# A change to a kernel

A Trainium2 kernel in raw Bass. Each change is traced through the code before it is run; then its result is given, and at the end why.

## The inputs

From the reference program:

~~~python
D_MODEL = 1024
BATCH = 1
SEQ = 512
DEPTH = 1
PLE_DIM = 256
ATTN_WIDTH = D_MODEL // 2
DIFF_HEADS = 4
DIFF_HEAD_DIM = ATTN_WIDTH // DIFF_HEADS // 2
CONV_WIDTH = D_MODEL // 2
CONV_KERNEL = 31
N_EXPERTS = 32
TOP_K = 4
EXPERT_FF = D_MODEL
SWIGLU_ALPHA = 1.702
SWIGLU_LIMIT = 7.0
Q_BLOCK = 128
MOE_BLOCK = 128
EPS = 1e-5
IN_COLS = 3 * ATTN_WIDTH + 2 * CONV_WIDTH + 2 * D_MODEL
kernel_name = "hybrid_diffattn_conformer_moe_ple"
_drawn_inputs = setup_inputs
def setup_inputs(seed: int = 0) -> dict:
    key = jax.random.key(seed)
    ks = iter(jax.random.split(key, 32))
    def nrm(shape, fan_in):
        return jax.random.normal(next(ks), shape, jnp.float32) * (fan_in ** -0.5)
    def gain(shape):
        return 1.0 + 0.02 * jax.random.normal(next(ks), shape, jnp.float32)
    def small(shape, s=0.02):
        return s * jax.random.normal(next(ks), shape, jnp.float32)
    L, D, E, F = DEPTH, D_MODEL, N_EXPERTS, EXPERT_FF
    return {
        "x": jax.random.normal(next(ks), (BATCH, SEQ, D), jnp.float32),
        "p": jax.random.normal(next(ks), (DEPTH, BATCH, SEQ, PLE_DIM), jnp.float32),
        "g_mix": gain((L, D)),
        "w_in": nrm((L, D, IN_COLS), D),
        "lambda_q1": small((L, DIFF_HEAD_DIM), 0.1),
        "lambda_k1": small((L, DIFF_HEAD_DIM), 0.1),
        "lambda_q2": small((L, DIFF_HEAD_DIM), 0.1),
        "lambda_k2": small((L, DIFF_HEAD_DIM), 0.1),
        "g_subln": gain((L, 2 * DIFF_HEAD_DIM)),
        "w_attn_out": nrm((L, ATTN_WIDTH, D), ATTN_WIDTH),
        "w_dw": nrm((L, CONV_KERNEL, CONV_WIDTH), CONV_KERNEL),
        "b_dw": small((L, CONV_WIDTH)),
        "g_conv_ln": gain((L, CONV_WIDTH)),
        "b_conv_ln": small((L, CONV_WIDTH)),
        "w_conv_out": nrm((L, CONV_WIDTH, D), CONV_WIDTH),
        "w_o": nrm((L, D, D), D),
        "g_ffn": gain((L, D)),
        "w_router": nrm((L, D, E), D),
        "b_router": small((L, E), 0.01),
        "w_gate_up": nrm((L, E, D, 2 * F), D),
        "b_gate_up": small((L, E, 2 * F)),
        "w_down": nrm((L, E, F, D), F),
        "b_down": small((L, E, D)),
        "w_ple": nrm((L, PLE_DIM, D), PLE_DIM),
        "g_ple": gain((L, D)),
        "w_ple_gate": nrm((L, D, D), D),
        "g_final": gain((D,)),
    }
def setup_inputs(seed=0):
    import zlib
    import numpy as np
    out = dict(_drawn_inputs(seed))
    spreads = {}
    factors = {'b_conv_ln': 3.356,
     'b_gate_up': 6.061,
     'b_down': 6.936,
     'g_ple': 131.88,
     'g_final': 22.187,
     'g_conv_ln': 2.7,
     'g_subln': 2.771}
    for name, (base, spread) in spreads.items():
        noise = np.random.default_rng([zlib.crc32(name.encode()), seed]).standard_normal(out[name].shape)
        drawn = base * np.exp(spread * noise) if base else spread * noise
        out[name] = __import__('jax').numpy.asarray(drawn.astype(out[name].dtype))
    for name, factor in factors.items():
        out[name] = (out[name] * factor).astype(out[name].dtype)
    return out
~~~

## The kernel

This version passes the check below. Parts that the changes do not touch are left out, as marked.

~~~python
from contextlib import ExitStack
# ... lines 2 to 7 stand in the diff
ACT = mybir.ActivationFunctionType
AX_X = mybir.AxisListType.X
P = 128
BANK = 512
EPS = 1e-5
NEG = -1e30
SLOTS = 6
BT = P
def trunk_layer(nc, x, p, g_mix, w_in, lambda_q1, lambda_k1, lambda_q2, lambda_k2, g_subln,
# ... lines 17 to 19 left out
    S, D = x.shape[1], x.shape[2]
    AW = w_attn_out.shape[1]
    CW = w_conv_out.shape[1]
    PLE = p.shape[3]
    E = w_router.shape[2]
    F = w_down.shape[2]
    TAPS = w_dw.shape[1]
    HD = g_subln.shape[1]
    H = AW // HD
    QD = HD // 2
    TOP = 4
    TB = S // P
    KD = D // P
    FT = F // P
    CT = CW // P
    PAD = TAPS - 1
    ZW = S + PAD + 2
    MAXB = S * TOP // BT + E
# ... lines 38 to 43 stand in the diff
    out_t = out.rearrange("a (t q) d -> q (a t) d", q=P)
    u_rows = nc.dram_tensor("u_rows", (S, D), F32, kind="Internal").ap()
    sum_rows = nc.dram_tensor("sum_rows", (S + BT, D), F32, kind="Internal").ap()
# ... lines 47 to 60 left out
    uses = [len([i for i in range(len(dense)) if i % SLOTS == s]) for s in range(SLOTS)]
    with ExitStack() as ctx:
        def sb(name, shape, dt=F32):
            return ctx.enter_context(nc.sbuf_tensor(name, shape, dt))
        def sem(name):
            return ctx.enter_context(nc.semaphore(name))
# ... lines 67 to 77 stand in the diff
        uT = UT[:, :].rearrange("p (k s) -> p k s", k=KD)
# ... lines 79 to 85 stand in the diff
        pple = R1[:, :].rearrange("p (t d) -> p t d", t=TB)
        v_sb = R2[:, 0:2048].rearrange("p (t n) -> p t n", t=TB)
        z = R2[:, 2048:2048 + CT * ZW].rearrange("p (t s) -> p t s", t=CT)
        C0 = 2048 + CT * ZW
        conv = R2[:, C0:C0 + 2048].rearrange("p (t s) -> p t s", t=CT)
        u_tok = R2[:, 0:4096].rearrange("p (t d) -> p t d", t=TB)
        ex = R4[:, 0:2048].rearrange("p (b c k) -> p b c k", b=2, c=2)
        a_T = R4[:, 2048:3072].rearrange("p (b s) -> p b s", b=2)
        sg = R4[:, 3072:5120].rearrange("p (t s) -> p t s", t=4)
        junk = R4[:, 0:D]
# ... lines 96 to 106 stand in the diff
            q0 += n
            return R2[:, q0 - n:q0]
        lg = rt(TB * E).rearrange("p (t e) -> p t e", t=TB)
# ... lines 110 to 115 left out
        oh_j = UT[:, 0:16 * BT].rearrange("p (t k j) -> p t k j", t=TB, k=TOP)
        oh_r = R2[:, 0:16 * 3 * MAXB].rearrange("p (t k a b) -> p t k a b", t=TB, k=TOP, a=3)
        ident = sb("ident", [P, P])
        ones = sb("ones", [P, P])
        before = sb("before", [P, P])
        cmask = sb("cmask", [P, P])
        iota = sb("iota", [P, BT])
        tokid = sb("tokid", [P, TB])
# ... lines 124 to 131 stand in the diff
        rs = sb("rs", [P, TB])
        rr = sb("rr", [P, TB])
        oss = sb("oss", [P, TB, H])
# ... lines 135 to 166 left out
        from_tab = sb("from_tab", [BT, MAXB], I32)
        to_tab = sb("to_tab", [BT, MAXB], I32)
        from_c = sb("from_c", [BT, 1], I32)
        to_c = sb("to_c", [BT, 1], I32)
        gate_c = sb("gate_c", [BT, 1])
# ... lines 172 to 176 left out
        ring_in = [sem(f"ring_in{s}") for s in range(SLOTS)]
# ... lines 178 to 188 left out
        setup_out = sem("setup_out")
# ... lines 190 to 239 left out
        ple_out = sem("ple_out")
        u_stored = sem("u_stored")
        sum_stored = sem("sum_stored")
# ... lines 243 to 250 stand in the diff
        sig_ready = sem("sig_ready")
# ... lines 252 to 258 stand in the diff
        h2_in = sem("h2_in")
        pg = sem("pg")
        pg_sig = sem("pg_sig")
# ... lines 262 to 268 stand in the diff
                      "ple": (ple_mm, 8)}
        block = ctx.enter_context(nc.Block())
        def slot_of(name):
# ... lines 272 to 278 left out
        GUC, DNC = 4, 2
# ... lines 280 to 286 left out
        def chunk_slot(c):
            return flat(ring[:, c, :], 8 if c < GUC else 4)
        @block.sync
        def _(sp):
            sp.dma_start(x_sb, x_t).then_inc(x_in, 16)
            for i, (name, src) in enumerate(dense):
                if i >= SLOTS:
                    sp.wait_ge(*multiplied[dense[i - SLOTS][0]])
                k = src.shape[1]
                n = k * src.shape[2]
                sp.dma_start(flat(slot_of(name)[:, 0:n], k), src).then_inc(ring_in[i % SLOTS], 16)
                if name == "wo1":
                    sp.wait_ge(branch, KD)
                    sp.dma_start(x_sb, x_t).then_inc(x_again, 16)
                if name == "ple":
                    sp.dma_start(p_sb, p_t).then_inc(p_in, 16)
            for c in range(SLOTS):
                lies = max(i for i in range(len(dense)) if i % SLOTS == c)
                sp.wait_ge(*multiplied[dense[lies][0]])
                sp.dma_start(chunk_slot(c), expert_chunk(0, c)).then_inc(ring_in[c], 16)
            sp.wait_ge(tables, 1)
            with sp.Fori(1, E) as e:
# ... lines 309 to 321 stand in the diff
            for t in range(TB):
                sp.wait_ge(out_ready, t + 1)
                sp.dma_start(out_t[:, t, :], u_tok[:, t, :]).then_inc(out_stored, 16)
            sp.wait_ge(out_stored, 16 * TB)
        @block.gpsimd
        def _(pool):
            n = 0
            def link(ins):
                nonlocal n
                n += 1
                ins.then_inc(pool_step, 1)
                pool.wait_ge(pool_step, n)
# ... lines 334 to 355 left out
            nc.gpsimd.dma_start(sum_rows[S:S + BT, :], y_sb).then_inc(sum_stored, 16)
            pool.wait_ge(sum_stored, 16)
            pool.wait_ge(base_ready, 2 * TB)
            nc.gpsimd.dma_start(sum_rows[0:S, :].rearrange("(t q) d -> q t d", q=P), x_sb)\
                .then_inc(sum_stored, 16)
            pool.wait_ge(u_stored, 16)
            pool.wait_ge(tables, 1)
            total = pool.value_load(starti[0:1, E:E + 1], min_val=1, max_val=MAXB - 1)
            link(nc.gpsimd.tensor_copy(from_c[:, :], from_tab[:, 0:1]))
# ... lines 365 to 385 stand in the diff
                                             in_=y_sb, in_offset=None, compute_op=ALU.add)\
                    .then_inc(scattered, 16)
                pool.wait_ge(scattered, (b + 1) * 16)
                nc.gpsimd.sem_inc(y_free, 1)
            pool.wait_ge(gathered, (total + 1) * 16)
        @block.scalar
        def _(act):
            n = 0
            def link(ins):
                nonlocal n
                n += 1
                ins.then_inc(act_step, 1)
                act.wait_ge(act_step, n)
            def row(v):
                return v.rearrange("(a n) -> a n", a=1) if len(v.shape) == 1 else v
            def load(dst, src):
                act.dma_start(dst, src).then_inc(small_in, 16)
            act.dma_start(gB[0][:, :], g_mix.to_broadcast([P, D])).then_inc(gains_in[0], 16)
            act.dma_start(gB[1][:, :], g_ffn.to_broadcast([P, D])).then_inc(gains_in[1], 16)
            load(R1[0:TAPS, 0:512], w_dw.rearrange("l j c -> (l j) c"))
# ... lines 406 to 412 stand in the diff
            load(b_rt[:, :], b_router.to_broadcast([P, E]))
            load(w_rt[:, :, :], w_router.rearrange("l (k q) e -> q (l k) e", q=P))
            act.wait_ge(consts, 9)
# ... lines 416 to 418 left out
            nc.scalar.activation(rs[:, :], ss[:, :], ACT.Sqrt, bias=epsc[:, 0:1], scale=1.0 / D)\
                .then_inc(roots, 1)
            for t in range(TB):
                for h in range(2):
                    act.wait_ge(turned, 2 * t + h + 1)
                    nc.scalar.activation(uT[:, 4 * h:4 * h + 4, t * P:(t + 1) * P],
                                         ps[:, 4 + (2 * t + h) % 4, :].rearrange("p (k s) -> p k s", k=4),
                                         ACT.Copy).then_inc(turned_out, 1)
            act.wait_ge(zpad0, 1)
            for i in range(20):
# ... lines 429 to 431 left out
                if j == 0:
                    ins = nc.scalar.activation(z[:, t, PAD:PAD + S], src, ACT.Copy)
                elif j == 1:
# ... lines 435 to 441 stand in the diff
                    ins = nc.scalar.activation(kT[:, t, :], src, ACT.Copy)
                else:
                    ins = nc.scalar.activation(v_sb[:, t, :], src, ACT.Copy)
                ins.then_inc(proj_out, 1)
            nc.scalar.activation(lame[:, :], lam2[:, :], ACT.Exp).then_inc(lam_exp, 1)
            def exps(i):
# ... lines 448 to 451 left out
                for c in range(2):
                    nc.scalar.activation(ex[:, i % 2, c, 0:w], ps[:, 4 + 2 * (i % 2) + c, 0:w], ACT.Exp,
                                         bias=nmx[:, i % 2, c:c + 1],
                                         accum_out=den[:, i % 2, c:c + 1]).then_inc(exped, 1)
            def turned_a(i):
# ... lines 457 to 460 left out
                nc.scalar.activation(a_T[:, i % 2, 0:w], ps[:, i % 2, 0:w], ACT.Copy).then_inc(a_out, 1)
            def results(i):
                h, t = i // TB, i % TB
                act.wait_ge(pv, i + 1)
                nc.scalar.activation(o_tok[:, t, h * HD:(h + 1) * HD], ps[:, 2, (i % 4) * P:(i % 4 + 1) * P],
                                     ACT.Copy).then_inc(o_cp, 1)
# ... lines 467 to 478 left out
            act.wait_ge(conv_c, CT)
# ... lines 480 to 485 left out
            nc.scalar.activation(ors[:, :, :], oss[:, :, :], ACT.Sqrt, bias=epsc[:, 1:2],
                                 scale=1.0 / (HD * (1.0 - LAM_INIT) ** 2)).then_inc(o_root, 1)
            for t in range(CT):
                act.wait_ge(conv_n, t + 1)
                nc.scalar.activation(sg[:, t, :], conv[:, t, :], ACT.Sigmoid,
                                     bias=cvec[:, t, TAPS + 2:TAPS + 3],
                                     scale=cvec[:, t, TAPS + 1:TAPS + 2]).then_inc(conv_ready, 1)
            for h in range(H):
                act.wait_ge(o_turned, h + 1)
                nc.scalar.activation(o_T[:, h, :], ps[:, h, :], ACT.Copy).then_inc(o_out, 1)
# ... lines 496 to 503 left out
            act.wait_ge(m_ready, KD)
            for t in range(TB):
                act.wait_ge(h1_half, 2 * t + 2)
                link(nc.scalar.activation(junk, x_sb[:, t, :], ACT.Square, accum_out=ss[:, t:t + 1]))
                nc.scalar.activation(rs[:, t:t + 1], ss[:, t:t + 1], ACT.Sqrt, bias=epsc[:, 0:1],
                                     scale=1.0 / D).then_inc(roots, 1)
                for h in range(2):
                    act.wait_ge(turned, 8 + 2 * t + h + 1)
                    nc.scalar.activation(uT[:, 4 * h:4 * h + 4, t * P:(t + 1) * P],
                                         ps[:, 4 + (2 * t + h) % 4, :].rearrange("p (k s) -> p k s", k=4),
                                         ACT.Copy).then_inc(turned_out, 1)
            act.dma_start(gB[0][:, :], g_ple.to_broadcast([P, D])).then_inc(gains_in[0], 16)
# ... lines 516 to 521 stand in the diff
                act.wait_ge(ptr, k + 1)
                nc.scalar.activation(pT[:, k, :], ps[:, 2 + k, :], ACT.Copy).then_inc(pT_out, 1)
            for i in range(2 * TB):
                act.wait_ge(ple_mm, i + 1)
                nc.scalar.activation(pple[:, i // 2, (i % 2) * 512:(i % 2 + 1) * 512], ps[:, 4 + i % 2, :],
                                     ACT.Copy).then_inc(ple_out, 1)
# ... lines 528 to 550 stand in the diff
                link(nc.scalar.activation(junk, x_sb[:, t, :], ACT.Square, accum_out=ss[:, t:t + 1]))
            nc.scalar.activation(rs[:, :], ss[:, :], ACT.Sqrt, bias=epsc[:, 0:1], scale=1.0 / D)\
                .then_inc(roots, 1)
            for t in range(TB):
                for h in range(2):
                    act.wait_ge(turned, 16 + 2 * t + h + 1)
                    nc.scalar.activation(uT[:, 4 * h:4 * h + 4, t * P:(t + 1) * P],
                                         ps[:, 4 + (2 * t + h) % 4, :].rearrange("p (k s) -> p k s", k=4),
                                         ACT.Copy).then_inc(turned_out, 1)
            for i in range(2 * TB):
# ... lines 561 to 563 left out
                nc.scalar.activation(sg[:, i % 4, :], ps[:, i % 4, :], ACT.Sigmoid).then_inc(pg_sig, 1)
            for t in range(TB):
                act.wait_ge(h3_half, 2 * t + 2)
                link(nc.scalar.activation(junk, x_sb[:, t, :], ACT.Square, accum_out=ss[:, t:t + 1]))
                nc.scalar.activation(rs[:, t:t + 1], ss[:, t:t + 1], ACT.Sqrt, bias=epsc[:, 0:1],
                                     scale=1.0 / D).then_inc(roots, 1)
        @block.vector
        def _(dve):
            n = 0
            def link(ins):
                nonlocal n
                n += 1
                ins.then_inc(dve_step, 1)
                dve.wait_ge(dve_step, n)
            def norm(src, dst, g):
                for t in range(TB):
                    nc.vector.scalar_tensor_tensor(dst[:, t, :], src[:, t, :], rr[:, t:t + 1], g[:, :],
                                                   ALU.mult, ALU.mult).then_inc(normed, 1)
            dve.wait_ge(roots, 1)
            dve.wait_ge(gains_in[0], 16)
            link(nc.vector.reciprocal(rr[:, :], rs[:, :]))
            norm(x_sb, x_sb, gB[0])
# ... lines 586 to 593 stand in the diff
            for t in range(CT):
# ... lines 595 to 601 stand in the diff
                                        cvec[:, t, TAPS:TAPS + 1], ALU.mult, ALU.add).then_inc(conv_tap, 1)
            with dve.Fori(1, TAPS) as j:
                for t in range(CT):
                    dve.wait_ge(conv_tap, j * CT + (t + 1 - CT))
                    nc.vector.scalar_tensor_tensor(conv[:, t, :], z[:, t, bass.ds(j, S)],
                                                   cvec[:, t, bass.ds(j, 1)], conv[:, t, :],
                                                   ALU.mult, ALU.add).then_inc(conv_tap, 1)
            dve.wait_ge(conv_tap, TAPS * CT)
# ... lines 610 to 623 left out
            def mix(i):
# ... lines 625 to 630 left out
                nc.vector.scalar_tensor_tensor(ex[:, b, 0, 0:w], ex[:, b, 1, 0:w], nrl[:, b:b + 1],
                                               ex[:, b, 0, 0:w], ALU.mult, ALU.add).then_inc(mixed, 1)
# ... lines 633 to 646 left out
            for t in range(CT):
                nc.vector.tensor_tensor(conv[:, t, :], conv[:, t, :], ex[:, 0, 1, :], ALU.mult).then_inc(conv_n, 1)
# ... lines 649 to 655 left out
            for t in range(CT):
# ... lines 657 to 659 left out
                nc.vector.tensor_tensor(conv[:, t, :], conv[:, t, :], sg[:, t, :], ALU.mult).then_inc(conv_out, 1)
            for k in range(KD):
# ... lines 662 to 666 left out
                nc.vector.tensor_tensor(mT[:, k, :], mT[:, k, :], sg[:, k % 2, :], ALU.add).then_inc(m_ready, 1)
            dve.wait_ge(x_again, 16)
            dve.wait_ge(gains_in[1], 16)
            for t in range(TB):
                for h in range(2):
# ... lines 672 to 674 left out
                    nc.vector.tensor_tensor(xs, xs, ps[:, i % 4, :], ALU.add).then_inc(h1_half, 1)
                dve.wait_ge(roots, 1 + t + 1)
                link(nc.vector.reciprocal(rr[:, t:t + 1], rs[:, t:t + 1]))
                nc.vector.scalar_tensor_tensor(u_tok[:, t, :], x_sb[:, t, :], rr[:, t:t + 1], gB[1][:, :],
                                               ALU.mult, ALU.mult).then_inc(normed, 1)
# ... lines 680 to 732 left out
            link(nc.vector.tensor_tensor(oh_j.rearrange("p t k j -> p (t k) j"),
                                         iota[:, :].unsqueeze(1).to_broadcast([P, nj, BT]),
                                         slf[:, 0, :].unsqueeze(2).to_broadcast([P, nj, BT]), ALU.is_equal))
            link(nc.vector.tensor_tensor(oh_r[:, :, :, 2, :].rearrange("p t k b -> p (t k) b"),
                                         iota[:, 0:MAXB].unsqueeze(1).to_broadcast([P, nj, MAXB]),
                                         slf[:, 1, :].unsqueeze(2).to_broadcast([P, nj, MAXB]), ALU.is_equal))
            link(nc.vector.tensor_tensor(oh_r[:, :, :, 1, :].rearrange("p t k b -> p (t k) b"),
                                         oh_r[:, :, :, 2, :].rearrange("p t k b -> p (t k) b"),
                                         gate[:, :, :].rearrange("p t k -> p (t k)").unsqueeze(2)
                                         .to_broadcast([P, nj, MAXB]), ALU.mult))
# ... lines 743 to 748 stand in the diff
            link(nc.vector.tensor_copy(gate_tab[:, :], tab[:, 1, :]))
            link(nc.vector.tensor_scalar(inval, tab[:, 2, :], -1.0, 1.0, ALU.mult, ALU.add))
            link(nc.vector.scalar_tensor_tensor(tabf[:, 1, :], inval, spare[:, 0:1], tabf[:, 0, :],
                                                ALU.mult, ALU.add))
            link(nc.vector.tensor_copy(from_tab[:, :], tabf[:, 0, :]))
            nc.vector.tensor_copy(to_tab[:, :], tabf[:, 1, :]).then_inc(tables, 1)
            for i in range(2 * TB):
                dve.wait_ge(bdn, i + 1)
# ... lines 757 to 791 stand in the diff
            norm(x_sb, u_tok, gB[0])
            dve.wait_ge(gains_in[1], 32)
            for i in range(2 * TB):
# ... lines 795 to 797 left out
                link(nc.vector.tensor_tensor(sg[:, i % 4, :], sg[:, i % 4, :], pple[:, t, sl], ALU.mult))
                nc.vector.tensor_tensor(x_sb[:, t, sl], x_sb[:, t, sl], sg[:, i % 4, :], ALU.add)\
                    .then_inc(h3_half, 1)
            for t in range(TB):
# ... lines 802 to 804 left out
                nc.vector.scalar_tensor_tensor(u_tok[:, t, :], x_sb[:, t, :], rr[:, t:t + 1], gB[1][:, :],
                                               ALU.mult, ALU.mult).then_inc(out_ready, 1)
        @block.tensor
        def _(pe):
            def mm(o, a, b, start, stop, **kw):
                return nc.tensor.matmul(o, a, b, start=start, stop=stop, **kw)
            def arrived(name):
                i = at[name]
                pe.wait_ge(ring_in[i % SLOTS], 16 * (i // SLOTS + 1))
            def turn_rows(src, i):
                t, h = i // 2, i % 2
                for k in range(4):
                    last = nc.tensor.transpose(ps[:, 4 + i % 4, k * P:(k + 1) * P],
                                               src[:, t, (4 * h + k) * P:(4 * h + k + 1) * P], ident[:, :])
                last.then_inc(turned, 1)
            def weights(name, k):
                n = 8 if k == KD else k
                return flat(slot_of(name)[:, 0:n * (4096 // n)], n)
# ... lines 823 to 834 stand in the diff
                    pe.wait_ge(normed, i // 2 + 1)
                if i >= 4:
# ... lines 837 to 843 stand in the diff
                    arrived(name)
                if i >= 4:
                    pe.wait_ge(proj_out, i - 3)
                w = weights(name, KD)
                for k in range(KD):
                    cs = slice((i % 4) * P, (i % 4 + 1) * P)
                    if name == "v":
                        last = mm(ps[:, i % 4, :], uT[:, k, cs], w[:, k, :], k == 0, k == KD - 1)
# ... lines 852 to 883 left out
            for i in range(NI + 2):
                if i < NI:
                    score(i)
                if i == 2:
                    pe.wait_ge(conv_tap, TAPS * CT)
# ... lines 889 to 895 left out
            pe.wait_ge(conv_sq, CT)
# ... lines 897 to 919 left out
            for k in range(KD):
# ... lines 921 to 925 left out
                if k == 0:
                    pe.wait_ge(o_out, H)
                    pe.wait_ge(conv_out, CT)
# ... lines 929 to 951 left out
            pe.wait_ge(m_ready, KD)
# ... lines 953 to 1001 left out
            for i in range(2 * TB):
# ... lines 1003 to 1005 left out
                mm(ps[:, 2 + h, :], gdT[:, t * P:(t + 1) * P], b_dn[:, h * 512:(h + 1) * 512], True, True)\
# ... lines 1007 to 1010 left out
            def turn_x():
                for k in range(KD):
# ... lines 1013 to 1055 stand in the diff
                if i >= 4:
                    pe.wait_ge(turned_out, 16 + i - 3)
                turn_rows(u_tok, i)
            pe.wait_ge(turned_out, 24)
            for i in range(2 * TB):
                t, h = i // 2, i % 2
                if i < 2:
                    pe.wait_ge(ring_in[h], 16 * (uses[h] + E + 1))
# ... lines 1064 to 1087 left out
~~~

## The check

Each version is built for the chip and then run in the instruction-level simulator with its race detector on. The run must end, and the outputs must be finite and agree with the reference within bounds. A version can fail by a data race, a semaphore race, a deadlock, NaN or inf, wrong values, a read of memory that it has not written, or a refusal by the build. The simulator fills memory that was never written with NaN and refuses most reads of bytes that still belong to an earlier tile.

## Change 1, to the kernel above

~~~diff
--- before.py
+++ after.py
@@ -2,6 +2,7 @@
 import concourse.bass as bass
 from concourse import mybir
 F32 = mybir.dt.float32
+F32R = mybir.dt.float32r
 I32 = mybir.dt.int32
 U32 = mybir.dt.uint32
 ALU = mybir.AluOpType
@@ -38,6 +39,7 @@
     SCALE = float(QD) ** -0.5
     LAM_INIT = 0.2
     ALPHA, LIMIT = 1.702, 7.0
+    NB, KP = 4, 2
     assert (S, D, AW, CW, E, F, H) == (512, 1024, 512, 512, 32, 1024, 4) and TB == 4
     x_t = x.rearrange("a (t q) d -> q (a t) d", q=P)
     p_t = p.rearrange("l a (t q) d -> q (l a t) d", q=P)
@@ -67,11 +69,15 @@
         ps = ctx.enter_context(nc.psum_tensor("ps", [P, 8, BANK], F32))
         ring = sb("ring", [P, SLOTS, 4096])
         X = sb("X", [P, TB * D])
-        UT = sb("UT", [P, KD * S])
         R1 = sb("R1", [P, 4096])
-        R2 = sb("R2", [P, 2048 + CT * ZW + 2048])
-        R4 = sb("R4", [P, 5120])
         gB = [sb("gB0", [P, D]), sb("gB1", [P, D])]
+        RW = 2048 + CT * ZW + 2048
+        with ExitStack() as first_use:
+            UT, R2, R4 = (first_use.enter_context(nc.sbuf_tensor(name, [P, w], F32)) for name, w in
+                          (("UT", KD * S),
+                           ("R2", RW),
+                           ("R4", 5120)))
+        UTr, R2r, R4r = sb("UTr", [P, KD * S], F32R), sb("R2r", [P, RW], F32R), sb("R4r", [P, 5120], F32R)
         x_sb = X[:, :].rearrange("p (t d) -> p t d", t=TB)
         o_tok = X[:, 0:2048].rearrange("p (t d) -> p t d", t=TB)
         o_T = X[:, 2048:4096].rearrange("p (h s) -> p h s", h=H)
@@ -79,7 +85,6 @@
         qT = R1[:, 0:2048].rearrange("p (h s) -> p h s", h=H)
         kT = R1[:, 2048:4096].rearrange("p (h s) -> p h s", h=H)
         vecs = R1[0:TAPS + 3, 0:512]
-        bgu = R1[:, 512:1024].rearrange("p (a n) -> p a n", a=2)
         lamb = R1[:, 1024:1280].rearrange("p (a n) -> p a n", a=4)
         lprod = R1[:, 1280:1408].rearrange("p (a n) -> p a n", a=2)
         mT = R1[:, :].rearrange("p (k s) -> p k s", k=KD)
@@ -96,11 +101,15 @@
         xg = R4[0:BT, 0:1024]
         b_dn = R4[0:E, 0:1024]
         y_sb = R4[0:BT, 1024:2048]
-        xT = R4[:, 2048:3072].rearrange("p (k n) -> p k n", k=KD)
-        hT = R4[:, 3072:4096].rearrange("p (k n) -> p k n", k=FT)
-        gl_b = R4[:, 4096:5120].rearrange("p (b t g n) -> p b t g n", b=2, t=2, g=2)
-        gate_b, lin_b, sig_b, lg_b = (R2[:, 4096 + 512 * i:4608 + 512 * i].rearrange("p (b t n) -> p b t n", b=2, t=2)
-                                      for i in range(4))
+        x_hi = R4r[:, 2048:3072]
+        x_lo = R4r[:, 3072:4096]
+        hT = R4[:, 4096:5120].rearrange("p (k n) -> p k n", k=FT)
+        bgu = R4[0:2 * E, 3072:5120]
+        bgu_parts = R2r[0:2 * E, 4096:6144]
+        w_hi = R2r[:, 0:4096].rearrange("p (b k n) -> p b k n", b=NB, k=KP)
+        w_lo = UTr[:, 0:4096].rearrange("p (b k n) -> p b k n", b=NB, k=KP)
+        gate_b, lin_b, sig_b, lg_b, h_tok = (X[:, 512 * i:512 * (i + 1)].rearrange("p (b n) -> p b n", b=2)
+                                             for i in range(5))
         q0 = C0
         def rt(n):
             nonlocal q0
@@ -124,8 +133,12 @@
         spare = sb("spare", [BT, 1])
         gsub = sb("gsub", [P, HD])
         cvec = sb("cvec", [P, CT, TAPS + 3])
-        bias = sb("bias", [P, E, FT, 2])
-        bias_e = sb("bias_e", [P, FT, 2])
+        eye2 = sb("eye2", [2 * E, E])
+        own = sb("own", [2 * E, 2, E])
+        bounds = sb("bounds", [2 * E, 2])
+        sel2 = sb("sel2", [2 * E, 2, MAXB])
+        sel_tab = sb("sel_tab", [2 * E, MAXB])
+        sel_c = sb("sel_c", [2 * E, P], F32R)
         b_rt = sb("b_rt", [P, E])
         w_rt = sb("w_rt", [P, KD, E])
         ss = sb("ss", [P, TB])
@@ -243,8 +256,21 @@
         gathered = sem("gathered")
         scattered = sem("scattered")
         cols_ready = sem("cols_ready")
+        from_ready = sem("from_ready")
+        to_ready = sem("to_ready")
         x_turned = sem("x_turned")
-        xT_ready = sem("xT_ready")
+        x_hi_ready = sem("x_hi_ready")
+        hi_ready = sem("hi_ready")
+        lo_ready = sem("lo_ready")
+        piece_used = sem("piece_used")
+        bgu_in = sem("bgu_in")
+        bgu_hi = sem("bgu_hi")
+        bgu_split = sem("bgu_split")
+        sel_ready = sem("sel_ready")
+        x_split = sem("x_split")
+        down_in = sem("down_in")
+        h_turned = sem("h_turned")
+        hT_ready = sem("hT_ready")
         gu_done = sem("gu_done")
         gu_read = sem("gu_read")
         gate_ready = sem("gate_ready")
@@ -252,7 +278,6 @@
         h_ready = sem("h_ready")
         dve_block = sem("dve_block")
         down_done = sem("down_done")
-        y_read = sem("y_read")
         y_ready = sem("y_ready")
         y_free = sem("y_free")
         passed = {"pe": sem("pe_passed"), "pool": sem("pool_passed")}
@@ -262,7 +287,8 @@
         h3_half = sem("h3_half")
         out_ready = sem("out_ready")
         out_stored = sem("out_stored")
-        SMALL = 12 * 16
+        SMALL = 11 * 16
+        PC = KD // KP
         multiplied = {"conv_a": (proj, 4), "conv_g": (proj, 8), "q": (proj, 12), "k": (proj, 16), "v": (proj, 20),
                       "ga0": (gates, 4), "gb0": (gates, 4), "ga1": (gates, 8), "gb1": (gates, 8),
                       "ao": (branch, 8), "co": (branch, 8), "wo0": (wo_done, 7), "wo1": (wo_done, 8),
@@ -309,13 +335,13 @@
                 first = sp.value_load(starti[0:1, bass.ds(e, 1)], min_val=1, max_val=MAXB - 1)
                 for c in range(SLOTS):
                     if c < GUC:
-                        sp.wait_ge(gu_done, first * GUC + (c + 1))
+                        sp.wait_ge(lo_ready, first * (GUC * PC) + ((c + 1) * PC - GUC * PC))
                     else:
                         sp.wait_ge(down_done, first * DNC + (c + 1 - GUC))
                     sp.dma_start(chunk_slot(c), expert_chunk(e, c)).then_inc(ring_in[c], 16)
             total = sp.value_load(starti[0:1, E:E + 1], min_val=1, max_val=MAXB - 1)
             for c in range(2):
-                sp.wait_ge(gu_done, total * GUC + (c + 1))
+                sp.wait_ge(lo_ready, total * (GUC * PC) + ((c + 1) * PC - GUC * PC))
                 sp.dma_start(flat(ring[:, c, :], KD), cols(w_pg_v, c)).then_inc(ring_in[c], 16)
             sp.wait_ge(y_free, total + 1)
             sp.dma_start(x_sb, sum_rows[0:S, :].rearrange("(t q) d -> q t d", q=P)).then_inc(h2_in, 16)
@@ -365,21 +391,27 @@
             nc.gpsimd.indirect_dma_start(out=xg, out_offset=None, in_=u_rows[:, :],
                                          in_offset=bass.IndirectOffsetOnAxis(ap=from_c[:, 0:1], axis=0))\
                 .then_inc(gathered, 16)
+            nc.gpsimd.memset(gate_c[:, :], 0.0).then_inc(cols_ready, 1)
+            nc.gpsimd.tensor_copy(sel_c[:, :], sel_tab[:, 0:1].to_broadcast([2 * E, P])).then_inc(sel_ready, 1)
             pool.wait_ge(sum_stored, 32)
             nc.gpsimd.sem_inc(y_free, 1)
             with pool.Fori(0, total) as b:
                 pool.wait_ge(gathered, (b + 1) * 16)
                 pool.wait_ge(x_turned, b + 1)
-                nc.gpsimd.tensor_copy(from_c[:, :], from_tab[:, bass.ds(b + 1, 1)]).then_inc(cols_ready, 1)
-                pool.wait_ge(cols_ready, b * 3 + 1)
+                nc.gpsimd.tensor_copy(from_c[:, :], from_tab[:, bass.ds(b + 1, 1)]).then_inc(from_ready, 1)
+                pool.wait_ge(from_ready, b + 1)
                 nc.gpsimd.sem_inc(passed["pool"], 1)
                 nc.gpsimd.indirect_dma_start(out=xg, out_offset=None, in_=u_rows[:, :],
                                              in_offset=bass.IndirectOffsetOnAxis(ap=from_c[:, 0:1], axis=0))\
                     .then_inc(gathered, 16)
-                nc.gpsimd.tensor_copy(to_c[:, :], to_tab[:, bass.ds(b, 1)]).then_inc(cols_ready, 1)
+                pool.wait_ge(y_ready, b * 2 + 2)
                 nc.gpsimd.tensor_copy(gate_c[:, :], gate_tab[:, bass.ds(b, 1)]).then_inc(cols_ready, 1)
-                pool.wait_ge(cols_ready, b * 3 + 3)
-                pool.wait_ge(y_ready, (b + 1) * 2)
+                nc.gpsimd.tensor_copy(to_c[:, :], to_tab[:, bass.ds(b, 1)]).then_inc(to_ready, 1)
+                pool.wait_ge(gu_done, b * GUC + GUC)
+                nc.gpsimd.tensor_copy(sel_c[:, :], sel_tab[:, bass.ds(b + 1, 1)].to_broadcast([2 * E, P]))\
+                    .then_inc(sel_ready, 1)
+                pool.wait_ge(to_ready, b + 1)
+                pool.wait_ge(y_ready, b * 2 + 4)
                 nc.gpsimd.sem_inc(passed["pool"], 1)
                 nc.gpsimd.indirect_dma_start(out=sum_rows[:, :],
                                              out_offset=bass.IndirectOffsetOnAxis(ap=to_c[:, 0:1], axis=0),
@@ -406,7 +438,6 @@
             load(R1[TAPS:TAPS + 1, 0:512], b_dw)
             load(R1[TAPS + 1:TAPS + 2, 0:512], g_conv_ln)
             load(R1[TAPS + 2:TAPS + 3, 0:512], b_conv_ln)
-            load(bgu, b_gate_up.rearrange("l e (i n) -> (l e i) n", i=FT).rearrange("(a r) n -> r a n", a=2))
             for j, v in enumerate((lambda_q1, lambda_k1, lambda_q2, lambda_k2)):
                 load(lamb[:, j, :], v.to_broadcast([P, QD]))
             load(gsub[:, :], g_subln.to_broadcast([P, HD]))
@@ -435,7 +466,7 @@
                     ins = nc.scalar.activation(sg[:, t, :], src, ACT.Sigmoid)
                 elif j == 2:
                     if t == 0:
-                        act.wait_ge(setup_out, 2)
+                        act.wait_ge(setup_out, 1)
                         act.wait_ge(lam_dot, 1)
                     ins = nc.scalar.activation(qT[:, t, :], src, ACT.Copy, scale=SCALE)
                 elif j == 3:
@@ -516,6 +547,9 @@
             act.wait_ge(normed, 2 * TB)
             act.dma_start(gB[1][:, :], row(g_final).to_broadcast([P, D])).then_inc(gains_in[1], 16)
             act.dma_start(b_dn, b_down.rearrange("l e d -> (l e) d")).then_inc(bdn_in, 16)
+            for a in range(2):
+                act.dma_start(bgu[a * E:(a + 1) * E, :], b_gate_up.rearrange("l e n -> (l e) n"))\
+                    .then_inc(bgu_in, 16)
             act.wait_ge(top_ready, 1)
             nc.scalar.activation(ge[:, :, :], gd[:, :, :], ACT.Exp).then_inc(gexp, 1)
             for k in range(PLE // P):
@@ -528,23 +562,55 @@
             act.wait_ge(gd_turned, 1)
             nc.scalar.activation(gdT, ps[0:E, 6, :], ACT.Copy).then_inc(gdT_out, 1)
             act.wait_ge(tables, 1)
-            total = act.value_load(starti[0:1, E:E + 1], min_val=1, max_val=MAXB - 1)
-            with act.Fori(0, total) as b:
-                act.wait_ge(x_turned, b + 1)
-                nc.scalar.activation(xT, ps[:, 4:6, :].rearrange("p a (k n) -> p (a k) n", n=BT), ACT.Copy)\
-                    .then_inc(xT_ready, 1)
-                for c in range(GUC):
-                    act.wait_ge(gate_ready, b * GUC + c + 1)
-                    nc.scalar.activation(sig_b[:, c % 2], gate_b[:, c % 2], ACT.Sigmoid, scale=ALPHA)\
-                        .then_inc(sig_ready, 1)
-                act.wait_ge(cols_ready, b * 3 + 3)
+            act.wait_ge(bgu_in, 32)
+            nc.scalar.activation(bgu_parts, bgu, ACT.Copy).then_inc(bgu_hi, 1)
+            def results_out(b, more=0):
+                act.wait_ge(cols_ready, b + 1)
                 act.wait_ge(y_free, b + 1)
-                act.wait_ge(down_done, b * DNC + 2 * DNC)
+                act.wait_ge(down_done, b * DNC + DNC)
                 for h in range(2):
                     nc.scalar.activation(y_sb[:, h * 512:(h + 1) * 512], ps[0:BT, 6 + h, :], ACT.Copy,
                                          scale=gate_c[:, 0:1]).then_inc(y_ready, 1)
-                act.wait_ge(y_ready, b * 2 + 2)
-                nc.scalar.sem_inc(y_read, 2)
+            with act.Fori(0, E) as e:
+                first = act.value_load(starti[0:1, bass.ds(e, 1)], min_val=0, max_val=MAXB - 1)
+                end = act.value_load(starti[0:1, bass.ds(e + 1, 1)], min_val=1, max_val=MAXB - 1)
+                with act.Fori(first, end) as b:
+                    def hi(p):
+                        c = p // PC
+                        if p % PC == 0:
+                            act.wait_ge(ring_in[c], (e + (uses[c] + 1)) * 16)
+                        act.wait_ge(piece_used, b * (GUC * PC) + (p + 1))
+                        nc.scalar.activation(w_hi[:, p % NB], chunk_slot(c)[:, p % PC * KP:(p % PC + 1) * KP, :],
+                                             ACT.Copy).then_inc(hi_ready, 1)
+                    def hT_out(c):
+                        act.wait_ge(h_turned, b * GUC + (c + 3))
+                        nc.scalar.activation(hT[:, 2 * c:2 * c + 2, :],
+                                             ps[:, 2 + c % 2, 0:2 * BT].rearrange("p (k n) -> p k n", k=2),
+                                             ACT.Copy).then_inc(hT_ready, 1)
+                    act.wait_ge(x_turned, b + 1)
+                    nc.scalar.activation(x_hi, ps[:, 4:6, :].rearrange("p a n -> p (a n)"), ACT.Copy)\
+                        .then_inc(x_hi_ready, 1)
+                    for p in range(PC):
+                        hi(p)
+                    results_out(b)
+                    for c in range(GUC):
+                        if c < GUC - 1:
+                            for p in range(PC * (c + 1), PC * (c + 2)):
+                                hi(p)
+                                if c >= 1 and p % PC == 1:
+                                    hT_out(c - 1)
+                        else:
+                            hT_out(c - 1)
+                            act.wait_ge(ring_in[GUC], (e + (uses[GUC] + 1)) * 16)
+                            nc.scalar.sem_inc(down_in, 1)
+                        act.wait_ge(gate_ready, b * GUC + c + 1)
+                        nc.scalar.activation(sig_b[:, c % 2], gate_b[:, c % 2], ACT.Sigmoid, scale=ALPHA)\
+                            .then_inc(sig_ready, 1)
+                    hT_out(GUC - 1)
+                    act.wait_ge(ring_in[GUC + 1], (e + (uses[GUC + 1] + 1)) * 16)
+                    nc.scalar.sem_inc(down_in, 1)
+            total = act.value_load(starti[0:1, E:E + 1], min_val=1, max_val=MAXB - 1)
+            results_out(total)
             act.wait_ge(h2_in, 16)
             act.wait_ge(x_turned, total + 1)
             for t in range(TB):
@@ -586,8 +652,7 @@
             dve.wait_ge(setup_tr, 1)
             nc.vector.tensor_copy(cvec[:, :, :], ps[:, 0, 0:CT * (TAPS + 3)].rearrange("p (t j) -> p t j", t=CT))\
                 .then_inc(setup_out, 1)
-            nc.vector.tensor_copy(bias[:, :, :, :].rearrange("p (a e) i g -> p a g (e i)", a=2),
-                                  ps[:, 1, :].rearrange("p (a g r) -> p a g r", a=2, g=2)).then_inc(setup_out, 1)
+            link(nc.vector.tensor_tensor(eye2[:, :], ident[0:2 * E, 0:E], ident[0:2 * E, E:2 * E], ALU.add))
             dve.wait_ge(small_in, SMALL)
             link(nc.vector.tensor_tensor(lprod, lamb[:, 0:4:2, :], lamb[:, 1:4:2, :], ALU.mult))
             nc.vector.tensor_reduce(lam2[:, :], lprod, AX_X, ALU.add).then_inc(lam_dot, 1)
@@ -595,7 +660,7 @@
                 dve.wait_ge(proj_out, CT + t + 1)
                 nc.vector.tensor_tensor(z[:, t, PAD:PAD + S], z[:, t, PAD:PAD + S], sg[:, t, :], ALU.mult)\
                     .then_inc(z_ready, 1)
-            dve.wait_ge(setup_out, 2)
+            dve.wait_ge(setup_out, 1)
             for t in range(CT):
                 dve.wait_ge(z_ready, t + 1)
                 nc.vector.tensor_scalar(conv[:, t, :], z[:, t, 0:S], cvec[:, t, 0:1],
@@ -743,6 +808,13 @@
             for t in range(TB):
                 nc.vector.tensor_scalar(oh_r[:, t, :, 0, :], oh_r[:, t, :, 2, :], tokid[:, t:t + 1], None, ALU.mult)\
                     .then_inc(onehots, 1)
+            link(nc.vector.tensor_tensor(own[:, 0, :], startf[0:2 * E, 0:E], eye2[:, :], ALU.mult))
+            link(nc.vector.tensor_tensor(own[:, 1, :], startf[0:2 * E, 1:E + 1], eye2[:, :], ALU.mult))
+            link(nc.vector.tensor_reduce(bounds[:, :], own[:, :, :], AX_X, ALU.add))
+            for a in range(2):
+                link(nc.vector.tensor_scalar(sel2[:, a, :], iota[0:2 * E, 0:MAXB], bounds[:, a:a + 1], None,
+                                             ALU.is_ge))
+            link(nc.vector.tensor_tensor(sel_tab[:, :], sel2[:, 0, :], sel2[:, 1, :], ALU.subtract))
             dve.wait_ge(table, 1)
             tab = ps[0:BT, 7, 0:3 * MAXB].rearrange("p (a b) -> p a b", a=3)
             link(nc.vector.tensor_copy(tabf[:, 0, :], tab[:, 0, :]))
@@ -757,35 +829,45 @@
                 xs = x_sb[:, i // 2, (i % 2) * 512:(i % 2 + 1) * 512]
                 nc.vector.tensor_tensor(xs, xs, ps[:, 2 + i % 2, :], ALU.add).then_inc(base_ready, 1)
             dve.wait_ge(tables, 1)
-            nc.vector.sem_inc(gu_read, GUC)
-            with dve.Fori(0, E) as e:
-                first = dve.value_load(starti[0:1, bass.ds(e, 1)], min_val=0, max_val=MAXB - 1)
-                last = dve.value_load(starti[0:1, bass.ds(e + 1, 1)], min_val=1, max_val=MAXB - 1)
-                nc.vector.tensor_copy(bias_e[:, :, :], bias[:, bass.ds(e, 1), :, :]
-                                      .rearrange("p a i g -> p (a i) g")).then_inc(setup_out, 1)
-                with dve.Fori(first, last) as b:
-                    for c in range(GUC):
-                        o = c % 2
-                        dve.wait_ge(gu_done, b * GUC + (c + 1 + GUC))
-                        if c == 0:
-                            dve.wait_ge(setup_out, e + 3)
-                        g4 = ps[:, c, 0:4 * BT].rearrange("p (t g n) -> p t g n", t=2, g=2)
-                        nc.vector.tensor_tensor(gl_b[:, o], g4,
-                                                bias_e[:, 2 * c:2 * c + 2, :].unsqueeze(3)
-                                                .to_broadcast([P, 2, 2, BT]), ALU.add).then_inc(gu_read, 1)
-                        dve.wait_ge(gu_read, b * GUC + (c + 1 + GUC))
-                        nc.vector.tensor_scalar(gate_b[:, o], gl_b[:, o, :, 0, :], LIMIT, None, ALU.min)\
-                            .then_inc(gate_ready, 1)
-                        nc.vector.tensor_scalar(lin_b[:, o], gl_b[:, o, :, 1, :], LIMIT, -LIMIT, ALU.min, ALU.max)\
-                            .then_inc(dve_block, 1)
-                        dve.wait_ge(gate_ready, b * GUC + c + 1)
-                        dve.wait_ge(dve_block, b * (2 * GUC) + 2 * c + 1)
-                        nc.vector.scalar_tensor_tensor(lg_b[:, o], lin_b[:, o], 1.0, gate_b[:, o],
-                                                       ALU.add, ALU.mult).then_inc(dve_block, 1)
-                        dve.wait_ge(dve_block, b * (2 * GUC) + 2 * c + 2)
-                        dve.wait_ge(sig_ready, b * GUC + c + 1)
-                        nc.vector.tensor_tensor(hT[:, 2 * c:2 * c + 2, :], lg_b[:, o], sig_b[:, o], ALU.mult)\
-                            .then_inc(h_ready, 1)
+            nc.vector.sem_inc(gu_read, 2)
+            dve.wait_ge(bgu_hi, 1)
+            nc.vector.tensor_tensor(bgu_parts[E:2 * E, :], bgu[E:2 * E, :], bgu_parts[E:2 * E, :].bitcast(F32),
+                                    ALU.subtract).then_inc(bgu_split, 1)
+            total = dve.value_load(starti[0:1, E:E + 1], min_val=1, max_val=MAXB - 1)
+            with dve.Fori(0, total) as b:
+                def lo(p):
+                    c = p // PC
+                    dve.wait_ge(hi_ready, b * (GUC * PC) + (p + 1))
+                    nc.vector.tensor_tensor(w_lo[:, p % NB], chunk_slot(c)[:, p % PC * KP:(p % PC + 1) * KP, :],
+                                            w_hi[:, p % NB].bitcast(F32), ALU.subtract).then_inc(lo_ready, 1)
+                lo(0)
+                dve.wait_ge(x_hi_ready, b + 1)
+                dve.wait_ge(bgu_split, 1)
+                nc.vector.tensor_tensor(x_lo, ps[:, 4:6, :].rearrange("p a n -> p (a n)"), x_hi.bitcast(F32),
+                                        ALU.subtract).then_inc(x_split, 1)
+                for p in range(1, PC):
+                    lo(p)
+                dve.wait_ge(sum_stored, 32)
+                for c in range(GUC):
+                    o = c % 2
+                    if c < GUC - 1:
+                        for p in range(PC * (c + 1), PC * (c + 2)):
+                            lo(p)
+                    dve.wait_ge(gu_done, b * GUC + (c + 1))
+                    g2 = ps[0:BT, c % 2, :].rearrange("p (n g) -> p g n", g=2)
+                    nc.vector.tensor_scalar(gate_b[:, o], g2[:, 0, :], LIMIT, None, ALU.min)\
+                        .then_inc(gate_ready, 1)
+                    nc.vector.tensor_scalar(lin_b[:, o], g2[:, 1, :], LIMIT, -LIMIT, ALU.min, ALU.max)\
+                        .then_inc(gu_read, 1)
+                    dve.wait_ge(gate_ready, b * GUC + c + 1)
+                    dve.wait_ge(gu_read, b * GUC + (c + 3))
+                    nc.vector.scalar_tensor_tensor(lg_b[:, o], lin_b[:, o], 1.0, gate_b[:, o],
+                                                   ALU.add, ALU.mult).then_inc(dve_block, 1)
+                    dve.wait_ge(dve_block, b * GUC + (c + 1))
+                    dve.wait_ge(sig_ready, b * GUC + (c + 1))
+                    dve.wait_ge(h_turned, b * GUC + (c + 1))
+                    nc.vector.tensor_tensor(h_tok[:, o], lg_b[:, o], sig_b[:, o], ALU.mult)\
+                        .then_inc(h_ready, 1)
             dve.wait_ge(roots, 1 + TB + 1)
             dve.wait_ge(gains_in[0], 32)
             link(nc.vector.reciprocal(rr[:, :], rs[:, :]))
@@ -823,12 +905,8 @@
             pe.wait_ge(consts, 9)
             pe.wait_ge(small_in, SMALL)
             for t in range(CT):
-                nc.tensor.transpose(ps[:, 0, t * (TAPS + 3):(t + 1) * (TAPS + 3)],
-                                    vecs[:, t * P:(t + 1) * P], ident[0:TAPS + 3, 0:TAPS + 3])
-            for a in range(2):
-                for g in range(2):
-                    last = nc.tensor.transpose(ps[:, 1, (2 * a + g) * P:(2 * a + g + 1) * P],
-                                               bgu[:, a, g:2 * P:2], ident[:, :])
+                last = nc.tensor.transpose(ps[:, 0, t * (TAPS + 3):(t + 1) * (TAPS + 3)],
+                                           vecs[:, t * P:(t + 1) * P], ident[0:TAPS + 3, 0:TAPS + 3])
             last.then_inc(setup_tr, 1)
             for i in range(2 * TB):
                 if i % 2 == 0:
@@ -837,7 +915,7 @@
                     pe.wait_ge(turned_out, i - 3)
                 turn_rows(x_sb, i)
             pe.wait_ge(turned_out, 8)
-            pe.wait_ge(setup_out, 2)
+            pe.wait_ge(setup_out, 1)
             for i in range(20):
                 name = ("conv_a", "conv_g", "q", "k", "v")[i // 4]
                 if i % 4 == 0:
@@ -1013,43 +1091,65 @@
                     last = nc.tensor.transpose(ps[:, 4 + k // 4, (k % 4) * BT:(k % 4 + 1) * BT],
                                                xg[:, k * P:(k + 1) * P], ident[:, :])
                 last.then_inc(x_turned, 1)
-            nc.tensor.sem_inc(y_read, 2)
-            nc.tensor.sem_inc(gu_done, GUC)
+            nc.tensor.sem_inc(piece_used, NB)
+            nc.tensor.sem_inc(h_turned, 2)
+            nc.tensor.sem_inc(hT_ready, 2)
             nc.tensor.sem_inc(down_done, DNC)
             pe.wait_ge(gathered, 16)
             turn_x()
-            with pe.Fori(0, E) as e:
-                first = pe.value_load(starti[0:1, bass.ds(e, 1)], min_val=0, max_val=MAXB - 1)
-                end = pe.value_load(starti[0:1, bass.ds(e + 1, 1)], min_val=1, max_val=MAXB - 1)
-                with pe.Fori(first, end) as b:
-                    pe.wait_ge(xT_ready, b + 1)
-                    for c in range(GUC):
-                        pe.wait_ge(ring_in[c], (e + (uses[c] + 1)) * 16)
-                        pe.wait_ge(gu_read, b * GUC + (c + 1))
-                        w = chunk_slot(c)
-                        for tg in range(4):
-                            t, g = tg // 2, tg % 2
-                            for j in range(KD):
-                                last = mm(ps[:, c, tg * BT:(tg + 1) * BT],
-                                          w[:, j, t * 2 * P + g:(t + 1) * 2 * P:2], xT[:, j, :],
-                                          j == 0, j == KD - 1)
-                        last.then_inc(gu_done, 1)
-                    for c in range(2):
-                        pe.wait_ge(ring_in[GUC + c], (e + (uses[GUC + c] + 1)) * 16)
-                        w = chunk_slot(GUC + c)
-                        for j in range(4):
-                            i = 4 * c + j
-                            if i % 2 == 0:
-                                pe.wait_ge(h_ready, b * GUC + (i // 2 + 1))
-                            for k in range(2):
-                                if i == 0 and k == 0:
-                                    pe.wait_ge(y_read, b * 2 + 2)
-                                last = mm(ps[:, 6 + k, :], hT[:, i, :], w[:, j, k * BANK:(k + 1) * BANK],
-                                          i == 0, i == FT - 1)
+            pe.wait_ge(bgu_split, 1)
+            x_hi3 = x_hi.rearrange("p (k n) -> p k n", k=KD)
+            x_lo3 = x_lo.rearrange("p (k n) -> p k n", k=KD)
+            total = pe.value_load(starti[0:1, E:E + 1], min_val=1, max_val=MAXB - 1)
+            with pe.Fori(0, total) as b:
+                def turn_h(c):
+                    pe.wait_ge(h_ready, b * GUC + (c + 1))
+                    pe.wait_ge(hT_ready, b * GUC + (c + 1))
+                    nc.tensor.sem_inc(passed["pe"], 1)
+                    for k in range(2):
+                        last = nc.tensor.transpose(ps[:, 2 + c % 2, k * BT:(k + 1) * BT],
+                                                   h_tok[:, c % 2, k * P:(k + 1) * P], ident[:, :])
+                    last.then_inc(h_turned, 1)
+                for c in range(GUC):
+                    o = ps[:, c % 2, :]
+                    for p in range(PC * c, PC * (c + 1)):
+                        pe.wait_ge(lo_ready, b * (GUC * PC) + (p + 1))
+                        if p == 0:
+                            pe.wait_ge(x_split, b + 1)
+                        if p % PC == 0:
+                            pe.wait_ge(gu_read, b * GUC + (c + 1))
+                        for j in range(KP):
+                            k = p % PC * KP + j
+                            mm(o, x_hi3[:, k, :], w_hi[:, p % NB, j, :], k == 0, False)
+                            mm(o, x_lo3[:, k, :], w_hi[:, p % NB, j, :], False, False)
+                            last = mm(o, x_hi3[:, k, :], w_lo[:, p % NB, j, :], False, False)
+                        last.then_inc(piece_used, 1)
+                    if c == 0:
+                        pe.wait_ge(sel_ready, b + 1)
+                    mm(o, sel_c[:, :], bgu_parts[:, c * 512:(c + 1) * 512], False, True).then_inc(gu_done, 1)
+                    if c >= 1:
+                        turn_h(c - 1)
+                def down(i):
+                    c = i // 4
+                    if i % 4 == 0:
+                        pe.wait_ge(down_in, b * DNC + (c + 1))
+                    if i % 2 == 0:
+                        pe.wait_ge(hT_ready, b * GUC + (i // 2 + 3))
+                    if i == 0:
+                        pe.wait_ge(y_ready, b * 2 + 2)
+                    w = chunk_slot(GUC + c)
+                    for k in range(2):
+                        last = mm(ps[:, 6 + k, :], hT[:, i, :], w[:, i % 4, k * BANK:(k + 1) * BANK],
+                                  i == 0, i == FT - 1)
+                    if i % 4 == 3:
                         last.then_inc(down_done, 1)
-                    pe.wait_ge(gathered, (b + 2) * 16)
-                    nc.tensor.sem_inc(passed["pe"], 1)
-                    turn_x()
+                for i in range(FT):
+                    down(i)
+                    if i == 1:
+                        turn_h(GUC - 1)
+                        pe.wait_ge(gathered, (b + 2) * 16)
+                        nc.tensor.sem_inc(passed["pe"], 1)
+                        turn_x()
             for i in range(2 * TB):
                 if i % 2 == 0:
                     pe.wait_ge(normed, 2 * TB + i // 2 + 1)
~~~

### Trace

1. The diff in order.
   - `F32R`, `NB, KP = 4, 2`: piece constants.
   - `first_use`: UT, R2 and R4 are allocated and released, then `UTr`, `R2r`, `R4r` of the same widths.
   - `bgu` moves from R1 to R4[0:64, 3072:5120]. New views: `x_hi`, `x_lo`, `bgu_parts`, `w_hi`, `w_lo`; `hT` moves to R4[:, 4096:5120]. `gate_b` to `lg_b` move to X, where `h_tok` is new.
   - `eye2`, `own`, `bounds`, `sel2`, `sel_tab`, `sel_c` replace `bias`.
   - New semaphores; `y_read` and `xT_ready` go. SMALL is 11*16 and PC is 4.
   - SP: slots are released by `lo_ready`.
   - Pool: `gate_c` memset, `sel_c` copies, other `y_ready` thresholds.
   - ACT: `bgu` load and split, `results_out`, hi pieces, `hT_out`.
   - DVE: selection table, lo pieces, gate work in token rows.
   - PE: setup transposes cut, three-product matmuls, `turn_h`, `down`.

2. Aliases. Do the paired names cover the same bytes? Widths are KD*S = 4096, RW = 2048 + 2176 + 2048 = 6272, and 5120 in each set, all 4-byte elements, allocated in the same order after the release. Each F32R view is written before it is read: `w_hi` and `x_hi` by ACT, `w_lo` and `x_lo` by DVE, `bgu_parts` by ACT and then rows 32–63 by DVE. `bgu` is written and read as R4. No unwritten name turns up.

3. Setup. One load leaves, so SMALL drops by 16, and one `setup_out` increment leaves, so its waits fall to 1. These agree.

4. Ring release. SP waits `lo_ready >= first*16 + (c+1)*4 - 16`. For first = 1 and c = 0 this is 4, the four pieces of chunk 0 in block 0. `lo(p)` waits `hi_ready`, so ACT's read of the chunk is finished too. For the last block the index is first-1, which matches. Closed.

5. Selection. `sel_tab[r, b]` is [b >= start] minus [b >= next start], with rows repeated for the hi and lo bias parts. The copy of column `b + 1` reaches at most total <= MAXB - 1 = 47, inside 48 columns. `sel_c` is rewritten only after `gu_done >= 4b+4`, when the PE has read it; the PE then waits `sel_ready >= b+1`. Closed.

6. Banks. Gate-up uses banks 0 and 1, `turn_h` 2 and 3, `turn_x` 4 and 5, down 6 and 7. For bank reuse at c+2 the PE waits `gu_read >= 4b+c+3`, which is 2 preset plus DVE's c+1 `lin_b` reads. The `gate_b` read is covered as well: the `lo` pieces of chunk c+2 are issued after DVE's `gate_ready` wait for chunk c. Banks 4 and 5 are rewritten only after `x_split`, which follows `x_hi_ready`. Closed.

7. X as scratch. DVE waits `sum_stored >= 32` before writing `gate_b`, so the pool's store of `x_sb` has landed. Closed.

8. `bgu_parts` lies over the routing area of R2 that starts at 4224, and ACT writes it after `tables`, without waiting for `bdn`. Is `gdT` in that area? Its definition is left out, so this stays open and carries no verdict.

9. The delayed result. `results_out(b)` runs at the start of block b and evacuates block b-1; `results_out(0)` is a dummy, scaled by the zeroed `gate_c`. Its waits are `cols_ready >= b+1`, `y_free >= b+1` and `down_done >= 2b+2`; its two activations each increment `y_ready`.
   - b = 0: `cols_ready` is 1 from the memset, `down_done` is 2 from the preset, `y_free` is 1 from the pool's `sem_inc` after `sum_stored`. It passes, and `y_ready` becomes 2.
   - Pool, b = 0: `pool.wait_ge(y_ready, b * 2 + 2)` passes at 2. `gate_c` gets block 0's gates and `cols_ready` becomes 2. After `gu_done >= 4` comes `pool.wait_ge(y_ready, b * 2 + 4)`, which is 4. Only then does the scatter start, and only after `scattered` reaches 16 does `nc.gpsimd.sem_inc(y_free, 1)` bring `y_free` to 2.

10. Who raises `y_ready` to 4? Only `results_out(1)`. ACT reaches it in block 1 after `hi` of pieces 0–3. Its waits are `cols_ready >= 2` (met), `y_free >= 2`, and `down_done >= 4` (met once block 0's down ends). `y_free` is 1 there, since scatter 0 has not started.
   - ACT waits for `y_free` 2, which the pool gives after scatter 0.
   - The pool waits for `y_ready` 4, which ACT gives after `y_free` 2.
   This is a cycle.

11. Could another increment of `y_free` break it? Pool lines 334 to 355 are left out. SP, unchanged, waits `y_free >= total + 1` before it reads `sum_rows`, which is one preset plus one per scatter. A further preset in the passing version would let that read pass before the last scatter, so the printed count is one plus total. The parameter `more=0` is never used and changes no threshold. In the old loop `y_free >= b+1` stood beside the evacuation of block b itself, which the pool awaited with `(b + 1) * 2`. The pool's threshold and the block evacuated have moved by one; the `y_free` threshold has not.

12. Is a second block certain? 512*4 = 2048 assignments in blocks of 128 need at least 16 blocks, so total >= 16. Even with one block the tail call `results_out(total)` would wait `y_free >= 2` with the same result.

13. Remaining engines. The PE in block 1 would stop at `down(0)` on `y_ready >= 4`, and SP at later chunk releases; nothing there feeds `y_free`. The Trainium skill's page on debugging hangs lists an unsatisfiable set of semaphore waits as a usual cause of a hang.

14. Weighing. The cycle between `y_free` and `y_ready` holds on every schedule from block 1 on. The `gdT` overlap in step 8 is only possible, and rests on an unseen line. The forecast is a hang of ACT at `results_out(1)` and of the pool before its first scatter.

Verdict before the run: it deadlocks (chance of passing: 4 in 100).

### Result

The version deadlocked.

~~~text
DeadlockException: Deadlock detected!
simulate(): machine quiescent with 6 timeline(s) still parked — deadlock:
  Core 0: ACT waits for PL, PL waits for ACT.
  The program has branches, so an instruction said to be still to come may never run.
  Core 0: ACT is stuck at I-3101 (FusedRegOps, just before kernel.py:572): y_free (Sem203) is 1 and must be >= 2. PL I-292 (EventSemaphore, just after kernel.py:416) would add 1, but comes 3 instructions after I-287, where PL is stuck.
  Core 0: PL is stuck at I-287 (EventSemaphore, just before kernel.py:416): y_ready (Sem202) is 2 and must be >= 4. ACT I-751 (Activation, kernel.py:572) adds 1 on each pass of its loop, and ACT is stuck in that loop at I-3101; 3 more instructions would add to it.
  Core 0: SP is stuck at I-3080 (FusedRegOps, just before kernel.py:341): lo_ready (Sem185) is 20 and must be >= 24. DVE I-1577 (TensorTensor, kernel.py:841) adds 1 on each pass of its loop, and DVE is stuck in that loop at I-1599; 15 more instructions would add to it.
  Core 0: DVE is stuck at I-1599 (TensorTensor, kernel.py:841): hi_ready (Sem184) is 20 and must be >= 21. ACT I-731 (Activation, kernel.py:583) adds 1 on each pass of its loop, and ACT is stuck in that loop at I-3101; 15 more instructions would add to it.
  Core 0: PE is stuck at I-2764 (RegisterAlu, just before kernel.py:892): lo_ready (Sem185) is 20 and must be >= 21. DVE I-1577 (TensorTensor, kernel.py:841) adds 1 on each pass of its loop, and DVE is stuck in that loop at I-1599; 15 more instructions would add to it.
~~~

## Why change 1 failed

Another version passed the same check. Against the failing version:

~~~diff
--- before.py
+++ after.py
@@ -335,15 +335,15 @@
                 first = sp.value_load(starti[0:1, bass.ds(e, 1)], min_val=1, max_val=MAXB - 1)
                 for c in range(SLOTS):
                     if c < GUC:
-                        sp.wait_ge(lo_ready, first * (GUC * PC) + ((c + 1) * PC - GUC * PC))
+                        sp.wait_ge(lo_ready, first * (GUC * PC) + (c + 1) * PC)
                     else:
                         sp.wait_ge(down_done, first * DNC + (c + 1 - GUC))
                     sp.dma_start(chunk_slot(c), expert_chunk(e, c)).then_inc(ring_in[c], 16)
             total = sp.value_load(starti[0:1, E:E + 1], min_val=1, max_val=MAXB - 1)
             for c in range(2):
-                sp.wait_ge(lo_ready, total * (GUC * PC) + ((c + 1) * PC - GUC * PC))
+                sp.wait_ge(lo_ready, total * (GUC * PC) + (c + 1) * PC)
                 sp.dma_start(flat(ring[:, c, :], KD), cols(w_pg_v, c)).then_inc(ring_in[c], 16)
-            sp.wait_ge(y_free, total + 1)
+            sp.wait_ge(y_free, total + 2)
             sp.dma_start(x_sb, sum_rows[0:S, :].rearrange("(t q) d -> q t d", q=P)).then_inc(h2_in, 16)
             for t in range(TB):
                 sp.wait_ge(out_ready, t + 1)
@@ -394,7 +394,7 @@
             nc.gpsimd.memset(gate_c[:, :], 0.0).then_inc(cols_ready, 1)
             nc.gpsimd.tensor_copy(sel_c[:, :], sel_tab[:, 0:1].to_broadcast([2 * E, P])).then_inc(sel_ready, 1)
             pool.wait_ge(sum_stored, 32)
-            nc.gpsimd.sem_inc(y_free, 1)
+            nc.gpsimd.sem_inc(y_free, 2)
             with pool.Fori(0, total) as b:
                 pool.wait_ge(gathered, (b + 1) * 16)
                 pool.wait_ge(x_turned, b + 1)
@@ -830,6 +830,7 @@
                 nc.vector.tensor_tensor(xs, xs, ps[:, 2 + i % 2, :], ALU.add).then_inc(base_ready, 1)
             dve.wait_ge(tables, 1)
             nc.vector.sem_inc(gu_read, 2)
+            nc.vector.sem_inc(lo_ready, GUC * PC)
             dve.wait_ge(bgu_hi, 1)
             nc.vector.tensor_tensor(bgu_parts[E:2 * E, :], bgu[E:2 * E, :], bgu_parts[E:2 * E, :].bitcast(F32),
                                     ALU.subtract).then_inc(bgu_split, 1)
@@ -1113,7 +1114,7 @@
                 for c in range(GUC):
                     o = ps[:, c % 2, :]
                     for p in range(PC * c, PC * (c + 1)):
-                        pe.wait_ge(lo_ready, b * (GUC * PC) + (p + 1))
+                        pe.wait_ge(lo_ready, b * (GUC * PC) + (p + 1 + GUC * PC))
                         if p == 0:
                             pe.wait_ge(x_split, b + 1)
                         if p % PC == 0:
~~~

The wait pair is circular. `results_out(b)` now evacuates block b-1, yet it still waits `act.wait_ge(y_free, b + 1)`. The Pool raises `y_free` once by `nc.gpsimd.sem_inc(y_free, 1)` before its loop and once after each scatter. The scatter of block 0 now waits `pool.wait_ge(y_ready, b * 2 + 4)`, which is 4.

The dummy call `results_out(0)` brings `y_ready` to 2. The next two increments come from `results_out(1)`, which needs `y_free` >= 2 and finds 1. The Pool gives that second increment only after scatter 0, so each waits for the other. The message shows exactly this: `y_free` 1 of 2 at I-3101, `y_ready` 2 of 4 at I-287. DVE, PE and SP are held behind it at `lo_ready` and `hi_ready` 20, since ACT stopped after four pieces of block 1.

The repair presets `y_free` to 2 and moves SP's final wait to `total + 2`. `results_out(1)` then passes, `results_out(2)` needs 3 and so still follows scatter 0, and the final read still follows every scatter. That cures the order. The `lo_ready` lines add 16 to the count and to the thresholds, which cancels.

The deciding rule comes from the code. A chip would hang too (not run): the debugging page names unsatisfiable semaphore waits as a cause.

The trace in hindsight. The forecast was right. Step 10 decided it, with step 9's count of `y_ready` 2 and `y_free` 1, both of which the message prints.

Step 13 is false in "The PE in block 1 would stop at `down(0)` on `y_ready >= 4`": the PE stops earlier, at piece 4 of block 1, waiting `lo_ready` >= 21 with 20 present, because ACT never issues that hi piece.

Step 11 leaned on the left-out Pool lines; the message settles them, with `y_free` at 1. Step 8's doubt about `gdT` also rested on a left-out line; the repair diff changes no line there and the passing version passed, so the simulator reported no such race. That settles nothing about the chip.

To carry over. When a software pipeline delays the evacuation of a buffer by one block, recount the preset and every threshold of the buffer's free semaphore, running the dummy first call and the first real one by hand.
